# A change to a kernel

A Trainium2 kernel in raw Bass. Each change is traced through the code before it is run; then its result is given, and at the end why.

## The inputs

From the reference program:

~~~python
D_MODEL = 1024
BATCH = 1
SEQ = 512
DEPTH = 2
DEC_BATCH = 8
DEC_SEQ = 4
PAST_LEN = 256
PAGE_SIZE = 128
PLE_DIM = 256
GLA_HEADS = 4
GLA_DK = 64
GLA_DV = 128
GLA_RANK = 16
GLA_GATE_NORM = 16.0
MLSTM_HEADS = 4
MLSTM_DQK = 64
MLSTM_DV = 128
MLSTM_FGATE_BIAS = 3.0
DIFF_HEADS = 4
DIFF_DQK = 64
DIFF_DV = 2 * DIFF_DQK
ROT_DIM = DIFF_DQK // 4
ROPE_THETA = 500000.0
Q_BLOCK = 128
CHUNK = 64
D_FF = -(-8 * D_MODEL // (3 * 256)) * 256
EPS = 1e-6
N_BRANCH = 3
GLA_VW = GLA_HEADS * GLA_DV
MLSTM_VW = MLSTM_HEADS * MLSTM_DV
DIFF_VW = DIFF_HEADS * DIFF_DV
MIX_V = GLA_VW + MLSTM_VW + DIFF_VW
IN_SPLITS = (GLA_HEADS * GLA_DK, GLA_HEADS * GLA_DK, GLA_VW, GLA_VW, GLA_RANK,
             MLSTM_HEADS * MLSTM_DQK, MLSTM_HEADS * MLSTM_DQK, MLSTM_VW, MLSTM_VW, 2 * MLSTM_HEADS,
             2 * DIFF_HEADS * DIFF_DQK, 2 * DIFF_HEADS * DIFF_DQK, DIFF_VW)
D_IN = sum(IN_SPLITS)
kernel_name = 'hybrid_gla_mlstm_diffattn_decode_step'
~~~

The reference program's inputs, by name, type and shape:

~~~text
x_prompt: float32 [1, 512, 1024]
x_sample: float32 [8, 4, 1024]
cache_k: float32 [2, 20, 128, 8, 64]
cache_v: float32 [2, 20, 128, 4, 128]
state_gla: float32 [2, 8, 4, 64, 128]
state_mlstm_c: float32 [2, 8, 4, 64, 128]
state_mlstm_n: float32 [2, 8, 4, 64]
state_mlstm_m: float32 [2, 8, 4]
page_table: int32 [8, 2]
p_prompt: float32 [2, 1, 512, 256]
p_sample: float32 [2, 8, 4, 256]
g_mix: float32 [2, 1024]
w_in: float32 [2, 1024, 4632]
w_gla_gk: float32 [2, 16, 256]
b_gla_gk: float32 [2, 256]
g_gla_norm: float32 [2, 128]
b_mlstm_if: float32 [2, 8]
g_mlstm_norm: float32 [2, 128]
diff_lambda: float32 [2, 4, 64]
g_diff_norm: float32 [2, 128]
w_branch: float32 [2, 1536, 1024]
w_gate: float32 [2, 1024, 3072]
w_out: float32 [2, 1024, 1024]
g_ffn: float32 [2, 1024]
w_ffn_gate: float32 [2, 1024, 2816]
w_ffn_up: float32 [2, 1024, 2816]
w_ffn_down: float32 [2, 2816, 1024]
g_ple: float32 [2, 1024]
w_ple_gate: float32 [2, 1024, 1024]
w_ple_proj: float32 [2, 256, 1024]
g_final: float32 [1024]
~~~

## The kernel

This version passes the check below. Parts that the changes do not touch are left out, as marked.

~~~python
from contextlib import ExitStack
import concourse.bass as bass
from concourse import mybir
F32 = mybir.dt.float32
F32R = mybir.dt.float32r
I32 = mybir.dt.int32
ALU = mybir.AluOpType
ACT = mybir.ActivationFunctionType
AX = mybir.AxisListType
P = 128
D = 1024
KD = D // P
SEQ, DEC_BATCH, DEC_SEQ = 512, 8, 4
NS = DEC_BATCH * DEC_SEQ
T = SEQ + NS
# ... lines 16 to 19 left out
PAGE, PAGES = 128, 2
# ... lines 21 to 30 left out
COL_GLA, COL_LR, COL_ML, COL_IF, COL_DF = 0, 1536, 1552, 3088, 3096
RAW, SPLIT = 4, 2
# ... lines 33 to 41 left out
class Between:
    def __init__(self, piece, total):
        self.piece, self.total, self.n = piece, total, 0
    def __call__(self, count=1):
        for _ in range(min(count, self.total - self.n)):
            self.piece(self.n)
            self.n = self.n + 1
    def rest(self):
        self(self.total - self.n)
def halves(ap):
    return ap.rearrange("p (h n) -> p h n", h=2)
def program(nc, a, c, o):
    ctx = ExitStack()
    with ctx:
# ... lines 56 to 96 left out
        gains = fixed.put("gains", [P, 3, KD])
# ... lines 98 to 130 left out
        A = a_A.again().put("A", [P, 8, T])
        B = a_H.again().put("B", [P, 8, T])
# ... lines 133 to 187 left out
        u_g = t.put("u_g", [P, 2, T])
# ... lines 189 to 214 left out
        def signals(names):
            new = [ctx.enter_context(nc.semaphore(n)) for n in names.split()]
            sems.extend(new)
            return new
        s.const_in, s.io_in, s.io_turned, s.io_copied, s.io_out = signals(
            "const_in io_in io_turned io_copied io_out")
        s.par_in, s.greset_in, s.rreset_in, s.trig_in, s.gst_in, s.mst_in = signals(
            "par_in greset_in rreset_in trig_in gst_in mst_in")
        s.mn_in, s.ptok_in = signals(
            "mn_in ptok_in")
        s.w_in0, s.w_in1, s.w_in2, s.w_in3, s.wh_split, s.wl_split = signals(
            "w_in0 w_in1 w_in2 w_in3 wh_split wl_split")
# ... lines 227 to 246 left out
        s.ml_ab, s.ml_ln, s.ml_f, s.ml_rows, s.ml_ex, s.ml_col_ps = signals(
            "ml_ab ml_ln ml_f ml_rows ml_ex ml_col_ps")
        s.ml_col, s.ml_wi_ps, s.ml_wi, s.ml_kw, s.ml_d_ps, s.ml_d = signals(
            "ml_col ml_wi_ps ml_wi ml_kw ml_d_ps ml_d")
        s.ml_s_ps, s.ml_sd, s.ml_e_ps = signals(
            "ml_s_ps ml_sd ml_e_ps")
        s.ml_n_ps, s.ml_den_ps, s.ml_ad, s.ml_o, s.ml_c_ps, s.ml_c = signals(
            "ml_n_ps ml_den_ps ml_ad ml_o ml_c_ps ml_c")
        s.ml_qn, s.ml_kwm_ready = signals(
            "ml_qn ml_kwm_ready")
        s.rope_ps, s.rope_done, s.lam_sum, s.lam_exp, s.lam_ready = signals(
            "rope_ps rope_done lam_sum lam_exp lam_ready")
        s.sc_ps, s.nm_ready, s.e_ready, s.w_ready, s.wt_ps, s.wt_copied = signals(
            "sc_ps nm_ready e_ready w_ready wt_ps wt_copied")
        s.pv_ps, s.pv_copied = signals(
            "pv_ps pv_copied")
        s.page0, s.page1, s.vpage0, s.vpage1, s.vpage2, s.vpage3 = signals(
            "page0 page1 vpage0 vpage1 vpage2 vpage3")
        s.v_used, s.kt_copied, s.qbd_ready, s.ss_ps, s.ss_nm, s.ss_e = signals(
            "v_used kt_copied qbd_ready ss_ps ss_nm ss_e")
# ... lines 267 to 273 stand in the diff
            "p_ps p_copied ph_ready pl_ready")
        s.f_lin, s.f_silu, s.f_hid, s.fh_ready, s.fl_ready, s.e_lin = signals(
            "f_lin f_silu f_hid fh_ready fl_ready e_lin")
        [s.e_sig] = signals("e_sig")
        s.act_step, s.dve_step, s.y_ps, s.y_ready = signals(
            "act_step dve_step y_ps y_ready")
        s.w_in = [s.w_in0, s.w_in1, s.w_in2, s.w_in3]
# ... lines 281 to 318 left out
        CHUNK, OUT, cc, oo = {}, {}, 0, 0
# ... lines 320 to 325 left out
        def load_chunk(sp, n, view, src):
            if n >= RAW:
                sp.wait_ge(s.wl_split, n - (RAW - 1))
            sp.dma_start(view(raw[n % RAW]), src).then_inc(s.w_in[n % RAW], 16)
        def high_chunk(act, n, kb=KD):
            act.wait_ge(s.w_in[n % RAW], w_count(n, 0, 4))
            if n >= SPLIT:
                act.wait_ge(s.chunk_done, n - (SPLIT - 1))
            act.activation(wH[n % SPLIT][:, 0:kb, :], raw[n % RAW][:, 0:kb, :], ACT.Copy).then_inc(s.wh_split, 1)
        def low_chunk(pool, n, kb=KD):
            pool.wait_ge(s.wh_split, n + 1)
            pool.tensor_tensor(wL[n % SPLIT][:, 0:kb, :], raw[n % RAW][:, 0:kb, :], wH[n % SPLIT][:, 0:kb, :].bitcast(F32),
                               ALU.subtract).then_inc(s.wl_split, 1)
        def both_loop(pool, name, count=12, per=4):
            base = CHUNK[name]
            with pool.Fori(0, count // per) as i:
                for j in range(per):
                    n = base + j
                    pool.wait_ge(s.w_in[n % RAW], w_count(n, i, per))
                    pool.wait_ge(s.chunk_done, n + per * i - (SPLIT - 1))
                    pool.tensor_tensor(wH[n % SPLIT][:, :, :], raw[n % RAW][:, :, :],
                                       ones[:, 0:1].unsqueeze(1).to_broadcast([P, KD, P]), ALU.mult).then_inc(s.wh_split, 1)
                    pool.wait_ge(s.wh_split, n + 1 + per * i)
                    pool.tensor_tensor(wL[n % SPLIT][:, :, :], raw[n % RAW][:, :, :], wH[n % SPLIT][:, :, :].bitcast(F32),
                                       ALU.subtract).then_inc(s.wl_split, 1)
        def w_count(slot_chunk, i, per):
            slot = slot_chunk % RAW
            more = 48 if slot == CHUNK["small"] % RAW and slot_chunk >= CHUNK["small"] else 0
            return 16 * (slot_chunk // RAW + 1) + more + 16 * (per // RAW) * i
        def load_loop(sp, name, count, kb, source, per=4, first=0):
            base = CHUNK[name]
            def turn(i, start):
                for j in range(per):
                    n = base + j + per * i
                    if start + j >= RAW:
# ... lines 361 to 372 stand in the diff
                high_chunk(act, n)
            with act.Fori(1, count // per) as i:
                for j in range(per):
                    n = base + j
                    act.wait_ge(s.w_in[n % RAW], w_count(n, i, per))
                    act.wait_ge(s.chunk_done, n + per * i - (SPLIT - 1))
                    act.activation(wH[n % SPLIT][:, :, :], raw[n % RAW][:, :, :], ACT.Copy).then_inc(s.wh_split, 1)
        def low_loop(pool, name, count, kb, per=4):
            base = CHUNK[name]
            with pool.Fori(0, count // per) as i:
                for j in range(per):
                    n = base + j
                    pool.wait_ge(s.wh_split, n + 1 + per * i)
                    pool.tensor_tensor(wL[n % SPLIT][:, 0:kb(j), :], raw[n % RAW][:, 0:kb(j), :],
                                       wH[n % SPLIT][:, 0:kb(j), :].bitcast(F32), ALU.subtract).then_inc(s.wl_split, 1)
        def blocks_product(pe, n, slot, hi, lo, blocks, start, stop):
            for at, (wk, xk) in enumerate(blocks):
                for w, x in ((wH, hi), (wH, lo), (wL, hi)):
                    for half in range(2):
                        mm = pe.matmul(G[:, slot, half, 0:HALF], w[n % SPLIT][:, wk, :],
# ... lines 393 to 396 left out
        def panel_chunk(pe, n, out, hi, lo, i=0, per=0, before=None):
            pe.wait_ge(s.wl_split, n + 1 + per * i)
            if out >= 2 or per:
                pe.wait_ge(s.out_taken, out - 1 + per * i)
# ... lines 401 to 408 left out
        def panel_piece(pe, name, at):
            j, part = at // 4, at % 4
            n, out = CHUNK[name] + j, OUT[name] + j
            if part == 0:
                pe.wait_ge(s.wl_split, n + 1)
# ... lines 414 to 418 left out
        def panel_loop(pe, name, count, hi, lo, first=0, per=4):
            base, out = CHUNK[name], OUT[name]
# ... lines 421 to 425 left out
        def x_high(act, n, k, sq, gain, h_ready=None):
            if h_ready is not None:
                act.wait_ge(h_ready, k + 1)
            act.activation(xH[:, k, :], h[:, k, :], ACT.Copy, scale=gain[:, k:k + 1]).then_inc(s.xh_ready, 1)
# ... lines 430 to 437 left out
        def norm_factor(act, step, n):
            act.wait_ge(s.stat_ps, n + 1)
            step(act.activation(halves(rB[:, :]), M01, ACT.Ln, scale=1.0 / D, bias=epsc[:, 0:1]))
            act.activation(rB[:, :], rB[:, :], ACT.Exp, scale=-0.5).then_inc(s.r_ready, 1)
# ... lines 442 to 466 left out
        def branch_pe(pe, b, fill):
            for hd in range(HEADS):
                fill(1)
# ... lines 470 to 476 left out
        def branch_act(act, step, b, gate):
            if gate is not None:
                func, src = gate
# ... lines 480 to 482 left out
            for hd in range(HEADS):
                act.wait_ge(s.bn_ps, b * HEADS + hd + 1)
                act.activation(halves(rO[b][:, hd, :]), M01, ACT.Ln, scale=1.0 / DV,
                               bias=epsc[:, 0:1]).then_inc(s.bn_ln, 1)
            act.wait_ge(s.bn_ln, (b + 1) * HEADS)
# ... lines 488 to 494 stand in the diff
            if gate is not None:
                step(ins)
# ... lines 497 to 502 stand in the diff
        def take(dve, out, dst):
            dve.wait_ge(s.chunk_done, out + 1)
            dve.tensor_tensor(halves(dst), out2(out % 2), halves(rB[:, :]), ALU.mult).then_inc(s.out_taken, 1)
        def merge_chunks(b):
            n = CHUNK[f"merge{b}"]
            for q in range(KD // 2):
                yield n + 3 * q, "gate", 2 * q
                yield n + 3 * q + 1, "gate", 2 * q + 1
                yield n + 3 * q + 2, "branch", 2 * q
# ... lines 512 to 515 left out
        with nc.Fori(0, DEPTH) as layer:
            def at(x):
                return x[bass.ds(layer, 1)]
            with nc.Block() as block:
# ... lines 520 to 526 stand in the diff
                    for j in range(2):
                        sp.dma_start(bif[32 + 32 * j:32 + 32 * j + HEADS, :],
                                     at(a["b_mlstm_if"])[:, HEADS * j:HEADS * (j + 1)].rearrange("o p -> p o")).then_inc(s.par_in, 16)
                    sp.dma_start(wgk[:, :], at(a["w_gla_gk"]).rearrange("o r e -> (o r) e")).then_inc(s.par_in, 16)
                    sp.dma_start(lamv[:, :, :], at(a["diff_lambda"]).partition_broadcast(P).rearrange("p o r d -> p (o r) d")
# ... lines 532 to 539 stand in the diff
                    for at_col, col in ((0, COL_LR), (32, COL_IF), (64, COL_IF + HEADS), (96, COL_IF)):
                        sp.dma_start(raw[n % RAW][:, :, at_col:at_col + 32], win[:, :, col:col + 32]).then_inc(s.w_in[n % RAW], 16)
                    sp.dma_start(spill, h[:, :, :]).then_inc(s.spilled, 16)
# ... lines 543 to 546 left out
                    load_loop(sp, "ml", 12, lambda j: KD, lambda i, j: win[:, :, bass.ds(COL_ML + 4 * P * i + P * j, P)])
# ... lines 548 to 552 left out
                    load_df = Between(lambda j: load_chunk(sp, CHUNK["df"] + j, lambda r: r[:, :, :],
                                                           win[:, :, COL_DF + P * j:COL_DF + P * (j + 1)]), 12)
# ... lines 555 to 637 left out
                    load_loop(sp, "down", 4 * KD, lambda j: DOWN_K[j % 4][1],
                              lambda i, j: fd[:, DOWN_K[j % 4][0]:DOWN_K[j % 4][0] + DOWN_K[j % 4][1], bass.ds(2 * P * i + P * (j // 4), P)], per=8)
                    pg = at(a["w_ple_gate"]).rearrange("o (k p) e -> p (o k) e", p=P)
                    pp = at(a["w_ple_proj"]).rearrange("o (k p) e -> p (o k) e", p=P)
                    for q in range(2):
                        load_chunk(sp, CHUNK["ple"] + q, lambda r: r[:, :, :].rearrange("p (k o) n -> p k (o n)", k=KP),
                                   pp[:, :, 4 * P * q:4 * P * (q + 1)])
                    for m in range(KD):
                        load_chunk(sp, CHUNK["ple"] + 2 + m, lambda r: r[:, :, :], pg[:, :, P * m:P * (m + 1)])
# ... lines 647 to 649 left out
                    sp.wait_ge(s.kstore, 16 * 5)
                @block.gpsimd
# ... lines 652 to 660 stand in the diff
                    for n in range(10):
                        low_chunk(pool, CHUNK["ple"] + n)
                def gla_act(act, step):
                    to_tokens_act(act, TOK["gv"], lambda i, n: gv[0:n, i, :, :], HEADS * DV, HEADS)
                    for m in range(2):
# ... lines 666 to 670 left out
                        step(act.activation(g_az[:, :], g_az[:, :], ACT.Exp, scale=-1.0))
                        act.activation(g_az[:, :], g_az[:, :], ACT.Ln, bias=1.0).then_inc(s.gz_ln, 1)
                    act.wait_ge(s.g_b_ready, 2)
                    act.activation(g_E[:, :, :], g_b[:, :, :], ACT.Exp, scale=1.0 / 16).then_inc(s.g_e, 1)
                    act.wait_ge(s.g_qg, 1)
                    act.activation(g_E[:, :, :], g_b[:, :, :], ACT.Exp, scale=-1.0 / 16).then_inc(s.g_e, 1)
                    act.wait_ge(s.g_kg, 2)
                    act.activation(g_E[:, :, :], g_b[:, :, :], ACT.Exp, scale=1.0 / 16).then_inc(s.g_e, 1)
# ... lines 679 to 690 left out
                def gla_dve(dve, step):
                    def ml_out(n):
                        if n == 0:
                            dve.wait_ge(s.spilled, 16)
                        take(dve, OUT["ml"] + n, B[:, n, :] if n < 4 else mvf[:, n - 4, :] if n < 8 else B[:, n - 4, :])
                    taken = Between(ml_out, 12)
# ... lines 697 to 706 left out
                    for m in range(2):
# ... lines 708 to 715 left out
                        dve.tensor_tensor_scan(g_b[:, m, :], g_reset[:, :], g_E[:, m, :], 0.0, ALU.mult,
                                               ALU.add).then_inc(s.g_b_ready, 1)
# ... lines 718 to 730 left out
                    dve.tensor_tensor(g_kg[:, :, :], A[:, 2:4, :], g_E[:, :, :], ALU.mult).then_inc(s.g_kg, 1)
# ... lines 732 to 740 left out
                    dve.tensor_tensor(A[:, 2:4, :], A[:, 2:4, :], g_E[:, :, :], ALU.mult).then_inc(s.g_kd, 1)
# ... lines 742 to 754 left out
                    for n in range(NCH):
# ... lines 756 to 765 left out
                        step(dve.scalar_tensor_tensor(out=g_S[:, n, 0, :], in0=g_S[:, n - 1, 0, :], scalar=g_dec[:, 0, n:n + 1],
                                                      in1=ps[:, 0, :], op0=ALU.mult, op1=ALU.add))
                        dve.scalar_tensor_tensor(out=g_S[:, n, 1, :], in0=g_S[:, n - 1, 1, :], scalar=g_dec[:, 1, n:n + 1],
                                                 in1=ps[:, 1, :], op0=ALU.mult, op1=ALU.add).then_inc(s.g_s, 1)
# ... lines 770 to 774 left out
                    for b in range(DEC_BATCH):
# ... lines 776 to 778 left out
                        step(dve.scalar_tensor_tensor(out=g_Sin[:, b, 0, :], in0=g_Sin[:, b, 0, :], scalar=g_dec[:, 0, n:n + 1],
                                                      in1=ps[:, 0, :], op0=ALU.mult, op1=ALU.add))
                        dve.scalar_tensor_tensor(out=g_Sin[:, b, 1, :], in0=g_Sin[:, b, 1, :], scalar=g_dec[:, 1, n:n + 1],
                                                 in1=ps[:, 1, :], op0=ALU.mult, op1=ALU.add).then_inc(s.g_s, 1)
# ... lines 783 to 789 stand in the diff
                    pe.wait_ge(s.out_taken, 13)
                    for m in range(2):
                        if m:
                            fill(4)
                            pe.wait_ge(s.gz_min, 2)
                            pe.wait_ge(s.gz_abs, 1)
                        for half in range(2):
# ... lines 797 to 803 stand in the diff
                    pe.wait_ge(s.tok_copied, TOK["kd"] + 5)
                    def scores(i):
# ... lines 806 to 812 left out
                    for n in range(NCH):
# ... lines 814 to 816 left out
                        fill(1)
# ... lines 818 to 870 left out
                    pe.wait_ge(s.out_taken, OUT["ml"] + 12)
                    to_tokens_pe(pe, TOK["mv"], [mvf[:, m, :] for m in range(4)])
                    to_tokens_pe(pe, TOK["mk"], [B[:, 2 + m, :] for m in range(2)])
                def mlstm_act(act, step):
# ... lines 875 to 881 left out
                    act.activation(r_en[:, :], r_m[:, :], ACT.Exp, scale=-1.0).then_inc(s.ml_ex, 1)
                    for i, n in enumerate(TILES):
# ... lines 884 to 887 left out
                        for hd in range(HEADS):
                            act.activation(m_D[0:n, hd * n:(hd + 1) * n], M[0:n, 0, hd * n:(hd + 1) * n], ACT.Exp, scale=-1.0,
# ... lines 890 to 896 left out
                    branch_act(act, step, 1, (ACT.Sigmoid, B[:, 4:8, :]))
                def mlstm_dve(dve, step):
                    def df_out(n):
                        if n == 0:
# ... lines 901 to 906 stand in the diff
                    dve.sem_inc(s.ml_rows, 1)
                    taken()
                    step(dve.tensor_scalar(r_F[:, :], r_m[:, :], 0.0, None, ALU.min))
                    dve.wait_ge(s.ml_ln, 1)
                    step(dve.tensor_tensor(r_m[:, :], r_F[:, :], r_en[:, :], ALU.subtract))
# ... lines 912 to 918 stand in the diff
                    for b in range(DEC_BATCH):
                        t0 = SEQ + b * DEC_SEQ
                        step(dve.tensor_tensor_scan(r_g[:, t0:t0 + DEC_SEQ], r_d[:, t0:t0 + DEC_SEQ], r_a[:, t0:t0 + DEC_SEQ],
                                                    m_in[:, b:b + 1], ALU.add, ALU.max))
                    step(dve.tensor_tensor(r_m[:, :], r_F[:, :], r_g[:, :], ALU.add))
# ... lines 924 to 935 left out
                    taken()
# ... lines 937 to 961 left out
                    taken()
# ... lines 963 to 969 left out
                    for i, n in enumerate(TILES):
                        w = HEADS * n
                        if i and n == P:
                            if i > 1:
                                dve.wait_ge(s.ml_den_ps, i)
                            for p in range(2):
                                ins = dve.tensor_scalar(m_qnz[:, 2 * p:2 * p + 2, :], m_qwz[:, 2 * p:2 * p + 2, i * P:(i + 1) * P],
                                                        m_C[:, (i - 1) % 2, p, DV:DV + 1], None, ALU.mult)
# ... lines 978 to 984 stand in the diff
                        if i:
# ... lines 986 to 988 left out
                        if n == P:
# ... lines 990 to 993 left out
                            else:
                                for p in range(2):
                                    ins = dve.scalar_tensor_tensor(out=m_C[:, i % 2, p, :], in0=m_C[:, (i - 1) % 2, p, :],
                                                                   scalar=m_dec[:, p, i:i + 1], in1=ps[:, p, :],
                                                                   op0=ALU.mult, op1=ALU.add)
# ... lines 999 to 1005 left out
                        step(dve.reciprocal(m_ad[:, 0:w], m_ad[:, 0:w]))
                        dve.wait_ge(s.ml_n_ps, i + 1)
                        dve.tensor_tensor(oraw[1][:, :, i * P:i * P + n], M[:, 2, 0:w].rearrange("p (h t) -> p h t", h=HEADS),
                                          m_ad[:, 0:w].rearrange("p (h t) -> p h t", h=HEADS), ALU.mult).then_inc(s.ml_o, 1)
# ... lines 1010 to 1016 stand in the diff
                        ps = M[:, b % 2, 0:2 * (DV + 1)].rearrange("p (q v) -> p q v", q=2)
                        for p in range(2):
                            ins = dve.scalar_tensor_tensor(out=m_Cin[:, b, p, :], in0=m_Cin[:, b, p, :], scalar=m_dec[:, p, n:n + 1],
                                                           in1=ps[:, p, :], op0=ALU.mult, op1=ALU.add)
                            if p == 0:
                                step(ins)
# ... lines 1023 to 1034 stand in the diff
                        for j, row in enumerate((r_a, r_d)):
                            mm = pe.matmul(M[0:n, 0, 8 * i + 4 * j:8 * i + 4 * j + 4], row[:, i * P:i * P + n], ident[0:HEADS, 0:HEADS],
                                           start=True, stop=True)
                    mm.then_inc(s.ml_col_ps, 1)
                    fill(1)
# ... lines 1040 to 1045 left out
                    fill(4)
# ... lines 1047 to 1110 left out
                    fill(2)
                    pe.wait_ge(s.ml_kwm_ready, 1)
                    pe.wait_ge(s.ml_o, 5)
                    for b in range(DEC_BATCH):
# ... lines 1115 to 1120 left out
                        mm.then_inc(s.ml_c_ps, 1)
                        fill(1)
# ... lines 1123 to 1129 stand in the diff
                    for i, n in enumerate(TILES):
                        act.wait_ge(s.tok_ps, TOK["dk"] + i + 1)
# ... lines 1132 to 1139 stand in the diff
                        if n:
                            act.wait_ge(s.w_ready, n)
                        for m in range(2):
                            act.activation(d_e[:, m, 0:width], M[:, m, 0:width], ACT.Exp, bias=d_nm[:, m:m + 1],
# ... lines 1144 to 1150 left out
                    for n in range(PT * HEADS + 1):
                        if n < PT * HEADS:
# ... lines 1153 to 1183 stand in the diff
                    step(dve.tensor_tensor(ghead[:, 2:3], ghead[:, 2:3], lamc[:, 1:2], ALU.mult))
                    step(dve.scalar_tensor_tensor(out=lam[:, 6:7], in0=sign[:, 1:2], scalar=lam[:, 5:6], in1=sign[:, 0:1],
                                                  op0=ALU.mult, op1=ALU.add))
                    dve.wait_ge(s.trig_in, 32)
                    for n in range(8):
# ... lines 1189 to 1194 left out
                        step(dve.tensor_tensor(C[:, n, :], C[:, n, :], d_t1[:, :], ALU.add))
                        dve.sem_inc(s.rope_done, 1)
                        if n in (5, 7):
                            outputs()
# ... lines 1199 to 1212 left out
                    def weights(n):
# ... lines 1214 to 1220 left out
                        dve.scalar_tensor_tensor(out=d_w[:, 0:width], in0=d_e[:, 1, 0:width], scalar=d_rc[:, 1:2],
                                                 in1=d_w[:, 0:width], op0=ALU.mult, op1=ALU.add).then_inc(s.w_ready, 1)
# ... lines 1223 to 1234 left out
                    for g in range(2):
                        outputs(3 + g)
# ... lines 1237 to 1242 left out
                        step(dve.reciprocal(d_rc[:, 0:1], d_l[:, 0:1]))
# ... lines 1244 to 1246 left out
                        for pg in range(PAGES):
                            v = M[:, 1, pg * P:(pg + 1) * P].rearrange("p (j h c t) -> p (j h) t c", j=4, h=HEADS, c=2)
                            step(dve.tensor_reduce(d_wTs[:, pg, :, :, :].rearrange("p j h t -> p (j h) t"), v, AX.X, ALU.add))
                        v = M[0:NS, 1, 2 * P:3 * P].rearrange("p (j h c t) -> p (j h) t c", j=4, h=HEADS, c=2)
                        dve.tensor_reduce(d_wTn[:, :, :, :].rearrange("p j h t -> p (j h) t"), v, AX.X, ALU.add).then_inc(s.st_red, 1)
                        outputs(2)
                        dve.wait_ge(s.sp_ps, g + 1)
# ... lines 1254 to 1261 stand in the diff
                    for n in range(8):
                        if n >= 2:
                            fill(1)
# ... lines 1265 to 1271 left out
                    fill(6)
# ... lines 1273 to 1284 left out
                    def turn(n):
                        i = n // HEADS
                        fill(2)
                        pe.wait_ge(s.w_ready, n + 1)
                        pe.wait_ge(s.tok_copied, TOK["dk"] + 5)
                        if n:
                            pe.wait_ge(s.wt_copied, n)
                        for j in range(i + 1):
                            mm = pe.transpose(M[:, 2, j * P:(j + 1) * P], d_w[:, j * P:(j + 1) * P], ident[:, :])
                        mm.then_inc(s.wt_ps, 1)
# ... lines 1295 to 1313 left out
                    for g in range(2):
                        if g:
                            pe.wait_ge(s.sp_copied, g)
                        for j in range(4):
# ... lines 1318 to 1326 left out
                            pe.wait_ge(s.tok_copied, TOK["page"] + PAGES * (b + 1))
# ... lines 1328 to 1339 left out
                        for pg in range(PAGES):
                            pe.transpose(M[:, 1, pg * P:(pg + 1) * P], d_es[:, pg * P:(pg + 1) * P], ident[:, :])
                        pe.transpose(M[0:NS, 1, 2 * P:3 * P], d_es[:, 2 * P:2 * P + NS], ident[:, :]).then_inc(s.st_ps, 1)
                        fill(1)
                        pe.wait_ge(s.st_red, g + 1)
                        base = 2 * PAGE + NS
                        for hd in range(HEADS):
                            pe.matmul(M[:, 0, base + 16 * hd:base + 16 * (hd + 1)], dv[0:NS, PT, hd, :], d_wTn[:, :, hd, :],
                                      start=(hd == 0), stop=False, skip_group_check=True)
                        for j in range(4):
                            for pg in range(PAGES):
                                n = PAGES * (4 * g + j) + pg
                                pe.wait_ge(s.vpage[n % 2], 16 * (n // 2 + 1))
                                if pg:
                                    fill(1)
                                for hd in range(HEADS):
                                    c0 = base + 16 * hd + DEC_SEQ * j
                                    mm = pe.matmul(M[:, 0, c0:c0 + DEC_SEQ], d_V[:, n % 2, hd * DV:(hd + 1) * DV],
                                                   d_wTs[:, pg, j, hd, :], start=False, stop=(j == 3 and pg == 1),
# ... lines 1359 to 1375 stand in the diff
                    done, u = KD * b + m, u_g[:, m % 2, :]
                    if kind < 2:
                        if at == 0 and b == 0:
                            dve.wait_ge(s.tok_copied, TOK["dv"] + 5)
                        dve.wait_ge(s.chunk_done, n + kind + 1)
                        if done >= 2:
                            dve.wait_ge(s.u_mul, done - 1)
                        dve.tensor_tensor(halves(u), out2(out % 2), halves(rB[:, :]), ALU.mult).then_inc(s.u_lin, 1)
                        dve.wait_ge(s.u_lin, done + 1)
# ... lines 1385 to 1392 stand in the diff
                        dve.wait_ge(s.chunk_done, n + 3)
                    if b == 0:
                        step(dve.tensor_tensor(halves(MG[:, m, :]), out2(out % 2), halves(u), ALU.mult))
                        dve.sem_inc(s.out_taken, 1)
                        dve.sem_inc(s.u_mul, 1)
                    else:
                        step(dve.tensor_tensor(halves(u), out2(out % 2), halves(u), ALU.mult))
                        dve.sem_inc(s.out_taken, 1)
                        dve.tensor_tensor(MG[:, m, :], MG[:, m, :], u, ALU.add).then_inc(s.mg_ready, 1)
                        dve.wait_ge(s.mg_ready, KD * (b - 1) + m + 1)
                        dve.sem_inc(s.u_mul, 1)
                def merge_piece(pe, b, at):
                    c, part = at // 4, at % 4
                    q, kind = c // 3, c % 3
                    n, out = CHUNK[f"merge{b}"] + c, OUT[f"merge{b}"] + 4 * q
                    if part == 0:
                        pe.wait_ge(s.wl_split, n + 1)
                    if at == 8:
                        pe.wait_ge(s.bn_l, b + 1)
                    if kind < 2:
                        out += kind
                        blocks = [(2 * part, 2 * part), (2 * part + 1, 2 * part + 1)]
                        begin, end, hi, lo = part == 0, part == 3, xH, xL
                    else:
                        o, part = part // 2, part % 2
                        out += 2 + o
                        blocks = [(2 * k + o, k) for k in (2 * part, 2 * part + 1)]
                        begin, end, hi, lo = part == 0, part == 1, oH[b], oL[b]
                    if begin:
                        pe.wait_ge(s.out_taken, out - 1)
                    mm = blocks_product(pe, n, out % 2, hi, lo, blocks, begin, end)
                    if end:
                        mm.then_inc(s.first_done if kind == 2 and o == 0 else s.chunk_done, 1)
                def merged_act(act):
                    act.wait_ge(s.chunk_done, CHUNK["merge2"])
# ... lines 1428 to 1431 left out
                    act.dma_start(h[:, :, :], spill).then_inc(s.h_back, 16)
# ... lines 1433 to 1436 left out
                def add_to_h(dve, n, name, sem, gain, per=1):
                    if n == 1:
                        dve.wait_ge(s.h_back, 16)
                    for m in range(KD):
                        dve.wait_ge(s.chunk_done, CHUNK[name] + per * (m + 1))
                        dve.tensor_tensor(halves(h[:, m, :]), out2((OUT[name] + m) % 2), halves(h[:, m, :]), ALU.add).then_inc(sem, 1)
# ... lines 1443 to 1466 left out
                def ffn_act(act):
                    base = CHUNK["ffn"]
                    def high(j, i):
                        n = base + j
                        act.wait_ge(s.w_in[n % RAW], w_count(n, i, 4))
                        act.wait_ge(s.chunk_done, n + 4 * i - (SPLIT - 1))
                        act.activation(wH[n % SPLIT][:, :, :], raw[n % RAW][:, :, :], ACT.Copy).then_inc(s.wh_split, 1)
# ... lines 1474 to 1497 left out
                def ffn_dve(dve):
                    base, out = CHUNK["ffn"], OUT["ffn"]
                    def unit(u, at):
                        dve.wait_ge(s.chunk_done, base + 2 * at + 1)
# ... lines 1502 to 1504 left out
                        dve.wait_ge(s.chunk_done, base + 2 * at + 2)
# ... lines 1506 to 1526 left out
                def ple_act(act):
                    base = CHUNK["ple"]
                    for at in range(2, 2 + KD + 2):
# ... lines 1530 to 1532 left out
                        if m >= 0:
                            act.wait_ge(s.e_lin, m + 1)
                            act.activation(e_g[:, m % 2, :], e_g[:, m % 2, :], ACT.Sigmoid).then_inc(s.e_sig, 1)
# ... lines 1536 to 1541 left out
                def ple_dve(dve, step):
                    out = OUT["ple"]
                    for m in range(KD + 1):
                        if m < KD:
                            dve.wait_ge(s.chunk_done, CHUNK["ple"] + 2 + m + 1)
                            if m >= 2:
                                dve.wait_ge(s.e_mul, m - 1)
# ... lines 1549 to 1551 left out
                        if m:
                            u = m - 1
                            dve.wait_ge(s.e_sig, u + 1)
                            dve.tensor_tensor(e_p[:, u, :], e_p[:, u, :], e_g[:, u % 2, :], ALU.mult).then_inc(s.e_mul, 1)
                            dve.wait_ge(s.e_mul, u + 1)
                            dve.tensor_tensor(h[:, u, :], h[:, u, :], e_p[:, u, :], ALU.add).then_inc(s.h_ple, 1)
                def proj_pe(pe):
                    for q in range(2):
                        n = CHUNK["ple"] + q
                        pe.wait_ge(s.wl_split, n + 1)
# ... lines 1562 to 1568 left out
                def down_pe(pe):
                    def output(m, i, per):
                        for j, (k0, kb) in enumerate(DOWN_K):
                            n = CHUNK["down"] + 4 * m + j
                            pe.wait_ge(s.wl_split, n + 1 + 4 * per * i)
                            if j == 0:
                                pe.wait_ge(s.out_taken, OUT["down"] + m - 1 + per * i)
# ... lines 1576 to 1581 left out
                    with pe.Fori(1, KD // 2) as i:
# ... lines 1583 to 1589 left out
                            if not odd:
                                output(1, i, 2)
# ... lines 1592 to 1598 stand in the diff
                        x_high(act, 0, k, sq0, gains[:, 0, :])
# ... lines 1600 to 1610 stand in the diff
                            high_chunk(act, CHUNK["out"] + SPLIT + m)
                        else:
                            high_chunk(act, CHUNK["ffn"] + m - (KD - SPLIT))
                        x_high(act, 1, m, sq1, gains[:, 1, :], s.h_mix)
                    norm_factor(act, step, 1)
                    ffn_act(act)
                    for n in range(SPLIT, 4 * KD + SPLIT):
                        if n < 4 * KD:
                            high_chunk(act, CHUNK["down"] + n, DOWN_K[n % 4][1])
                        else:
                            high_chunk(act, CHUNK["ple"] + n - 4 * KD)
                        if n % 4 == 1 and n > SPLIT:
                            x_high(act, 2, n // 4 - 1, sq2, gains[:, 2, :], s.h_ffn)
# ... lines 1624 to 1626 left out
                def _(pe):
# ... lines 1628 to 1631 left out
                    panel_chunk(pe, 0, 0, xH, xL, before=x_and_stat)
                    stat(pe, 0, KD - 1, sq0)
# ... lines 1634 to 1646 stand in the diff
                        stat(pe, 1, m - 1, sq1)
                    panel_chunk(pe, CHUNK["ffn"], OUT["ffn"], xH, xL, before=x_there(pe, 1))
                    stat(pe, 1, KD - 1, sq1)
                    stats_done(pe, 1)
                    panel_chunk(pe, CHUNK["ffn"] + 1, OUT["ffn"] + 1, xH, xL)
# ... lines 1652 to 1658 left out
                    for m in range(KD):
                        panel_chunk(pe, CHUNK["ple"] + 2 + m, OUT["ple"] + KD + m, xH, xL, before=x_there(pe, 2) if m == 0 else None)
# ... lines 1661 to 1676 stand in the diff
                    ffn_dve(dve)
                    add_to_h(dve, 2, "down", s.h_ffn, gains[:, 2, :], 4)
# ... lines 1679 to 1794 left out
~~~

## The check

Each version is built for the chip and then run in the instruction-level simulator with its race detector on. The run must end, and the outputs must be finite and agree with the reference within bounds. A version can fail by a data race, a semaphore race, a deadlock, NaN or inf, wrong values, a read of memory that it has not written, or a refusal by the build. The simulator fills memory that was never written with NaN and refuses most reads of bytes that still belong to an earlier tile. The race detector takes semaphore waits and drains, with what follows from them, as order. Queue order serves between TensorE's matmuls and transposes, except in the row-tile case below; on another engine it does not order a compute instruction's write after an earlier compute instruction's read, whatever the distance. It also counts as data races, when nothing orders them, two engines on one PSUM bank and 32-partition quadrant, reads included; two matmuls from different row tiles of one tiling mode into one bank and quadrant; and two Pool instructions in which different Q7 cores both read or both write the same 16 partitions, the cores being counted from each operand's start partition. A wait on an engine's compute instruction covers its earlier compute instructions. Most reads of SBUF or PSUM bytes last written under another tensor's name are refused, padding included.

## Change 1, to the kernel above

~~~diff
--- before.py
+++ after.py
@@ -267,7 +267,7 @@
         s.ss_w, s.st_ps, s.st_red, s.sp_ps, s.sp_copied = signals(
             "ss_w st_ps st_red sp_ps sp_copied")
         s.first_done, s.proj_done, s.proj_taken = signals("first_done proj_done proj_taken")
-        s.e_mul, s.spilled, s.h_back = signals("e_mul spilled h_back")
+        s.e_mul, s.spilled, s.h_back, s.gain_in = signals("e_mul spilled h_back gain_in")
         s.u_lin, s.u_sig, s.u_mul, s.mg_ready, s.mh_ready, s.ml_split = signals(
             "u_lin u_sig u_mul mg_ready mh_ready ml_split")
         s.p_ps, s.p_copied, s.ph_ready, s.pl_ready = signals(
@@ -361,12 +361,8 @@
                         sp.wait_ge(s.wl_split, n - (RAW - 1))
                     k = kb(j)
                     sp.dma_start(raw[(base + j) % RAW][:, 0:k, :], source(i, j)).then_inc(s.w_in[(base + j) % RAW], 16)
-            lead = 1 if base < RAW else 0
-            if lead:
-                turn(0, base)
-            if count // per > lead:
-                with sp.Fori(lead, count // per) as i:
-                    turn(i, RAW)
+            with sp.Fori(1 if base < RAW else 0, count // per) as i:
+                turn(i, RAW)
         def high_loop(act, name, count, per=4):
             base = CHUNK[name]
             for n in range(base + SPLIT, base + per):
@@ -488,7 +484,8 @@
             act.activation(rO[b][:, :, :], rO[b][:, :, :], ACT.Exp, scale=-0.5).then_inc(s.bn_r, 1)
             act.wait_ge(s.bn_o, b + 1)
             act.activation(oH[b][:, :, :], oraw[b][:, :, :], ACT.Copy).then_inc(s.bn_h, 1)
-        def branch_dve(dve, step, b, gate):
+        def branch_dve(dve, step, b, gate, between):
+            between()
             dve.wait_ge(s.bn_r, b + 1)
             ins = dve.scalar_tensor_tensor(out=oraw[b][:, :, :], in0=oraw[b][:, :, :], scalar=ghead[:, b:b + 1],
                                            in1=rO[b][:, :, :], op0=ALU.mult, op1=ALU.mult)
@@ -497,6 +494,7 @@
                 dve.wait_ge(s.bn_gate, b + 1)
                 ins = dve.tensor_tensor(oraw[b][:, :, :], oraw[b][:, :, :], gate, ALU.mult)
             ins.then_inc(s.bn_o, 1)
+            between()
             dve.wait_ge(s.bn_h, b + 1)
             dve.tensor_tensor(oL[b][:, :, :], oraw[b][:, :, :], oH[b][:, :, :].bitcast(F32),
                               ALU.subtract).then_inc(s.bn_l, 1)
@@ -520,7 +518,10 @@
                 @block.sync
                 def _(sp):
                     for j, n in enumerate(("g_mix", "g_ffn", "g_ple")):
-                        sp.dma_start(gains[:, j, :], at(a[n]).rearrange("o (k p) -> p (o k)", p=P)).then_inc(s.par_in, 16)
+                        sp.dma_start(gains[:, j, :], at(a[n]).rearrange("o (k p) -> p (o k)", p=P)).then_inc(s.gain_in, 16)
+                    win = at(a["w_in"]).rearrange("o (k p) e -> p (o k) e", p=P)
+                    for j in range(4):
+                        load_chunk(sp, CHUNK["gla"] + j, lambda r: r[:, :, :], win[:, :, COL_GLA + P * j:COL_GLA + P * (j + 1)])
                     for j, n in enumerate(("g_gla_norm", "g_mlstm_norm", "g_diff_norm")):
                         sp.dma_start(ghead[:, j:j + 1], at(a[n]).rearrange("o p -> p o")).then_inc(s.par_in, 16)
                     sp.dma_start(bgk[:, :], at(a["b_gla_gk"]).rearrange("o (k p) -> p (o k)", p=P)).then_inc(s.par_in, 16)
@@ -532,8 +533,6 @@
                                  ).then_inc(s.par_in, 16)
                     sp.dma_start(lamc[:, :], at(c["lamc"]).rearrange("o p n -> (o p) n")).then_inc(s.par_in, 16)
                     sp.dma_start(m_in[:, :], at(a["state_mlstm_m"]).rearrange("o b h -> h (o b)")).then_inc(s.par_in, 16)
-                    PARS = 16 * 13
-                    win = at(a["w_in"]).rearrange("o (k p) e -> p (o k) e", p=P)
                     load_loop(sp, "gla", 12, lambda j: KD, lambda i, j: win[:, :, bass.ds(COL_GLA + 4 * P * i + P * j, P)])
                     n = CHUNK["small"]
                     sp.wait_ge(s.wl_split, n - (RAW - 1))
@@ -652,9 +651,8 @@
                 def _(pool):
                     low_loop(pool, "gla", 12, lambda j: KD)
                     low_loop(pool, "small", 1, lambda j: KD, per=1)
-                    for name in ("ml", "df", "merge0", "merge1"):
+                    for name in ("ml", "df", "merge0", "merge1", "merge2"):
                         both_loop(pool, name)
-                    low_loop(pool, "merge2", 12, lambda j: KD)
                     low_loop(pool, "out", 8, lambda j: KD)
                     low_loop(pool, "ffn", 2 * KF, lambda j: KD)
                     low_loop(pool, "down", 4 * KD, lambda j: DOWN_K[j % 4][1], per=8)
@@ -783,7 +781,6 @@
                         if b % 2:
                             taken()
                     taken.rest()
-                    branch_dve(dve, step, 0, A[:, 4:8, :])
                 def gla_pe(pe, fill):
                     pe.wait_ge(s.out_taken, 12)
                     to_tokens_pe(pe, TOK["gv"], [gvf[:, m, :] for m in range(4)])
@@ -797,7 +794,7 @@
                             mm = pe.matmul(M[:, half, 0:HALF], wgk[:, m * P:(m + 1) * P], small[0:RANK, half * HALF:(half + 1) * HALF],
                                            start=True, stop=True)
                         mm.then_inc(s.gz_ps, 1)
-                    fill(13)
+                    fill(14)
                     pe.wait_ge(s.g_kd, 1)
                     to_tokens_pe(pe, TOK["kd"], [A[:, 2 + m, :] for m in range(2)])
                     fill(1)
@@ -901,6 +898,7 @@
                             dve.wait_ge(s.gstore, 32)
                         take(dve, OUT["df"] + n, C[:, n, :] if n < 8 else dvf[:, n - 8, :])
                     taken = Between(df_out, 12)
+                    branch_dve(dve, step, 0, A[:, 4:8, :], taken)
                     step(dve.memset(mv[:, :, :, DV:DV + 1], 1.0))
                     step(dve.tensor_scalar(r_a[:, :], small[32:32 + HEADS, :], bif[32:32 + HEADS, 0:1], None, ALU.add))
                     step(dve.tensor_scalar(r_m[:, :], small[64:64 + HEADS, :], bif[64:64 + HEADS, 0:1], None, ALU.add))
@@ -912,7 +910,6 @@
                     dve.wait_ge(s.rreset_in, 16)
                     step(dve.tensor_tensor_scan(r_F[:, :], r_reset[:, :], r_m[:, :], 0.0, ALU.mult, ALU.add))
                     step(dve.tensor_tensor(r_a[:, :], r_a[:, :], r_F[:, :], ALU.subtract))
-                    taken()
                     step(dve.memset(r_d[:, :], 0.0))
                     step(dve.tensor_copy(r_d[:, P:SEQ:P], r_F[:, P - 1:SEQ - P:P]))
                     step(dve.tensor_tensor_scan(r_g[:, 0:SEQ], r_d[:, 0:SEQ], r_a[:, 0:SEQ], 0.0, ALU.add, ALU.max))
@@ -978,7 +975,7 @@
                                 if p == 0:
                                     step(ins)
                             ins.then_inc(s.ml_qn, 1)
-                        if i < 3:
+                        if i in (0, 2):
                             taken()
                         dve.wait_ge(s.ml_s_ps, i + 1)
                         dve.wait_ge(s.ml_d, HEADS * (i + 1))
@@ -1010,7 +1007,7 @@
                     dve.tensor_tensor(m_kwm[:, :, :], m_kw[0:NS, PT, :, :].rearrange("p h d -> p (h d)").unsqueeze(1).to_broadcast(
                         [NS, DEC_BATCH, HEADS * DK]), seqm[:, :].unsqueeze(2).to_broadcast([NS, DEC_BATCH, HEADS * DK]),
                         ALU.mult).then_inc(s.ml_kwm_ready, 1)
-                    taken()
+                    taken(2)
                     for b in range(DEC_BATCH):
                         n = PT + b
                         dve.wait_ge(s.ml_c_ps, n + 1)
@@ -1023,12 +1020,12 @@
                         ins.then_inc(s.ml_c, 1)
                         if b % 4 == 3:
                             taken()
-                    branch_dve(dve, step, 1, B[:, 4:8, :])
+                    branch_dve(dve, step, 1, B[:, 4:8, :], taken)
                     taken.rest()
                 def mlstm_pe(pe, fill):
                     fill(3)
                     branch_pe(pe, 0, fill)
-                    fill(12)
+                    fill(14)
                     pe.wait_ge(s.ml_ex, 1)
                     pe.wait_ge(s.tok_copied, TOK["mk"] + 5)
                     for i, n in enumerate(TILES):
@@ -1123,7 +1120,7 @@
                     fill(2)
                     branch_pe(pe, 1, fill)
                     fill.rest()
-                def attention_act(act, step):
+                def attention_act(act, step, gates):
                     act.wait_ge(s.lam_sum, 1)
                     act.activation(lam[:, 2:4], lam[:, 0:2], ACT.Exp).then_inc(s.lam_exp, 1)
                     to_tokens_act(act, TOK["dv"], lambda i, n: dv[0:n, i, :, :], HEADS * DV, HEADS)
@@ -1132,8 +1129,7 @@
                         if i:
                             act.wait_ge(s.kstore, 16 * i)
                         act.activation(d_kout[0:n, :], M[0:n, 2 + (TOK["dk"] + i) % 2, :], ACT.Copy).then_inc(s.tok_copied, 1)
-                    gates = Between(lambda n: gate_exp(act, n // KD, n % KD), 2 * KD)
-                    gates(1)
+                    gates(2)
                     def exps(n):
                         width = P * (n // HEADS + 1)
                         act.wait_ge(s.nm_ready, n + 1)
@@ -1153,31 +1149,29 @@
                             exps(n)
                         if n:
                             turned(n - 1)
-                        if n % 2 or n == 16:
-                            gates(1)
+                        if n % 4 == 3:
+                            gates(2)
                     for g in range(2):
                         for j in range(4 * PAGES):
                             n = 4 * PAGES * g + j
                             act.wait_ge(s.tok_ps, TOK["page"] + n + 1)
                             if j % PAGES == 0 and n:
                                 act.wait_ge(s.ss_ps, n // PAGES)
-                            if j == 5:
-                                gates(1)
+                            if n == 4 * PAGES + 7:
+                                gates(2)
                             act.activation(d_KT[:, :, (j % PAGES) * PAGE:(j % PAGES + 1) * PAGE],
                                            M[:, 2 + n % 2, :].rearrange("p (h k) -> p h k", h=HEADS), ACT.Copy).then_inc(s.tok_copied, 1)
                         act.wait_ge(s.ss_nm, g + 1)
                         act.activation(d_es[:, :], M[:, 0, 0:2 * PAGE + NS], ACT.Exp, bias=d_nm[:, 0:1],
                                        accum_out=d_l[:, 0:1]).then_inc(s.ss_e, 1)
-                        gates(1)
-                    gates.rest()
+                        gates(2)
                     act.wait_ge(s.sp_copied, 2)
                     branch_act(act, step, 2, None)
-                def attention_dve(dve, step):
+                def attention_dve(dve, step, outputs):
                     for j in range(2):
                         step(dve.tensor_tensor(lamp[:, :], lamv[:, 2 * j, :], lamv[:, 2 * j + 1, :], ALU.mult))
                         step(dve.tensor_reduce(lam[:, j:j + 1], lamp[:, :], AX.X, ALU.add))
                     dve.sem_inc(s.lam_sum, 1)
-                    outputs = Between(lambda n: merge_output(dve, step, n // 16, n % 16), 32)
                     dve.wait_ge(s.lam_exp, 1)
                     step(dve.tensor_tensor(lam[:, 4:5], lam[:, 3:4], lam[:, 2:3], ALU.subtract))
                     step(dve.tensor_tensor(lam[:, 5:6], lam[:, 4:5], lamc[:, 0:1], ALU.subtract))
@@ -1254,8 +1248,8 @@
                         dve.tensor_copy(oraw[2][:, :, SEQ + 16 * g:SEQ + 16 * (g + 1)],
                                         M[:, 0, 2 * PAGE + NS:2 * PAGE + NS + 64].rearrange("p (h t) -> p h t", h=HEADS)
                                         ).then_inc(s.sp_copied, 1)
-                    outputs.rest()
-                    branch_dve(dve, step, 2, None)
+                    outputs(2 * 16 - outputs.n)
+                    branch_dve(dve, step, 2, None, outputs)
                 def attention_pe(pe, fill):
                     pe.wait_ge(s.out_taken, OUT["df"] + 12)
                     to_tokens_pe(pe, TOK["dv"], [dvf[:, m, :] for m in range(4)])
@@ -1359,17 +1353,11 @@
                                                    skip_group_check=True)
                                 mm.then_inc(s.v_used, 1)
                         pe.matmul(M[0:1, 1, 500:502], ones[:, 0:1], ones[:, 0:2], start=True, stop=True).then_inc(s.sp_ps, 1)
-                    fill.rest()
+                    fill(2 * 48 - fill.n)
                     branch_pe(pe, 2, fill)
-                def gate_exp(act, b, m):
+                def gate_sigmoid(act, b, m):
                     act.wait_ge(s.u_lin, KD * b + m + 1)
-                    act.activation(u_g[:, m % 2, :], u_g[:, m % 2, :], ACT.Exp, scale=-1.0).then_inc(s.u_sig, 1)
-                def merge_act(act):
-                    kinds = list(merge_chunks(2))
-                    for at in range(len(kinds) + SPLIT):
-                        high_chunk(act, CHUNK["merge2"] + at)
-                        if at >= SPLIT and kinds[at - SPLIT][1] == "gate":
-                            gate_exp(act, 2, kinds[at - SPLIT][2])
+                    act.activation(u_g[:, m % 2, :], u_g[:, m % 2, :], ACT.Sigmoid).then_inc(s.u_sig, 1)
                 def merge_output(dve, step, b, at):
                     q, kind = at // 4, at % 4
                     n, out, m = CHUNK[f"merge{b}"] + 3 * q, OUT[f"merge{b}"] + at, 2 * q + kind % 2
@@ -1385,8 +1373,6 @@
                         dve.sem_inc(s.out_taken, 1)
                         return
                     dve.wait_ge(s.u_sig, done + 1)
-                    step(dve.tensor_scalar(u, u, 1.0, None, ALU.add))
-                    step(dve.reciprocal(u, u))
                     if kind == 2:
                         dve.wait_ge(s.first_done, done // 2 + 1)
                     else:
@@ -1592,7 +1578,7 @@
                 @block.scalar
                 def _(act):
                     step = Steps(act, s.act_step)
-                    act.wait_ge(s.par_in, 16 * 13)
+                    act.wait_ge(s.gain_in, 16 * 3)
                     high_chunk(act, 0)
                     high_chunk(act, 1)
                     for k in range(KD):
@@ -1600,11 +1586,16 @@
                     norm_factor(act, step, 0)
                     high_loop(act, "gla", 12)
                     high_chunk(act, CHUNK["small"])
+                    act.wait_ge(s.par_in, 16 * 10)
                     gla_act(act, step)
                     mlstm_act(act, step)
-                    attention_act(act, step)
+                    gates = Between(lambda n: gate_sigmoid(act, n // KD, n % KD), 3 * KD)
+                    attention_act(act, step, gates)
+                    gates(2)
                     embed_act(act)
-                    merge_act(act)
+                    gates.rest()
+                    for j in range(SPLIT):
+                        high_chunk(act, CHUNK["out"] + j)
                     merged_act(act)
                     for m in range(KD):
                         if m < KD - SPLIT:
@@ -1634,13 +1625,15 @@
                     stats_done(pe, 0)
                     panel_chunk(pe, 1, 1, xH, xL)
                     panel_loop(pe, "gla", 12, xH, xL, 2)
+                    pe.wait_ge(s.par_in, 16 * 10)
                     panel_chunk(pe, CHUNK["small"], OUT["small"], xH, xL)
                     gla_pe(pe, Between(lambda n: panel_piece(pe, "ml", n), 48))
                     mlstm_pe(pe, Between(lambda n: panel_piece(pe, "df", n), 48))
-                    attention_pe(pe, Between(lambda n: merge_piece(pe, n // 48, n % 48), 96))
+                    fill = Between(lambda n: merge_piece(pe, n // 48, n % 48), 3 * 48)
+                    attention_pe(pe, fill)
+                    fill(4)
                     embed_pe(pe)
-                    for at_piece in range(48):
-                        merge_piece(pe, 2, at_piece)
+                    fill.rest()
                     panel_chunk(pe, CHUNK["out"], OUT["out"], mH, mL, before=lambda k: pe.wait_ge(s.ml_split, k + 1))
                     for m in range(1, KD):
                         panel_chunk(pe, CHUNK["out"] + m, OUT["out"] + m, mH, mL)
@@ -1661,16 +1654,17 @@
                 @block.vector
                 def _(dve):
                     step = Steps(dve, s.dve_step)
-                    dve.wait_ge(s.par_in, 16 * 13)
+                    dve.wait_ge(s.gain_in, 16 * 3)
                     for k in range(KD):
                         x_low(dve, 0, k, gains[:, 0, :])
+                    dve.wait_ge(s.par_in, 16 * 10)
                     dve.wait_ge(s.r_ready, 1)
                     gla_dve(dve, step)
                     mlstm_dve(dve, step)
-                    attention_dve(dve, step)
+                    outputs = Between(lambda n: merge_output(dve, step, n // 16, n % 16), 48)
+                    attention_dve(dve, step, outputs)
                     embed_dve(dve, step)
-                    for n in range(16):
-                        merge_output(dve, step, 2, n)
+                    outputs.rest()
                     merged_dve(dve)
                     add_to_h(dve, 1, "out", s.h_mix, gains[:, 1, :])
                     dve.wait_ge(s.r_ready, 2)
~~~

### Trace

1. Hunks in order.
 - Semaphore `gain_in` is added through `signals`.
 - `load_loop` loses its lead turn.
 - `branch_dve` takes a `between` callback, called twice.
 - SP sends the gains on `gain_in`, then chunks 0..3 into `raw[0..3]`, then the other parameters on `par_in`. `PARS` goes.
 - Pool: `merge2` moves from `low_loop` to `both_loop` (`wH`, `wL`, `wh_split`, `wl_split`).
 - `branch_dve(…, 0, …)` moves from GLA to mLSTM. `taken` and `fill` counts shift.
 - Gates: counts change, Exp becomes Sigmoid, and the add and reciprocal on `u` go.
 - `merge_act` goes. ScalarE now calls `high_chunk` on `CHUNK["out"] + j` after `gates.rest()`.
 - `outputs` and the PE `fill` now cover three branches. ScalarE and VectorE waits become `gain_in` 48 and `par_in` 160, and PE gets a new wait on `par_in` 160.

2. Parameter counts. Old `par_in`: 3 gains, 3 ghead, bgk, 2 bif, wgk, lamv, lamc, m_in = 13. New: 10 on `par_in`, 3 on `gain_in`. The waits 16*10 and 16*3 are the full totals, so a partial DMA increment cannot pass them. `wgk` is read by PE only after its own `pe.wait_ge(s.par_in, 16 * 10)`. VectorE's `x_low` and ScalarE's `x_high` read `gains` after 48. `bgk`, `bif`, `m_in` and `lamv` come after 160. Closed by those waits.

3. Loads. The four `load_chunk` calls have n < RAW, so they have no wait and put 16 on each `w_in`. The loop then has i = 1, 2: chunks 4..11, first wait `wl_split >= 1`, last `>= 8`. Other loops have base >= RAW and start at 0, as formerly. Columns COL_GLA + 128*j match. Each slot's count is unchanged, so `w_count` holds.

4. Sigmoid. Formerly Exp(-x), +1, reciprocal; now Sigmoid(x): the same value. `u_g` is SBUF and fp32. The next VectorE reader waits `u_sig >= done + 1`.

5. Gate counts on ScalarE: 2 at the start, 2 each at n = 3, 7, 11, 15 (10), 2 after g=0 (12), 2 at n = 15 of the pages (14), 2 after g=1 (16). Then `gates(2)` gives 18, and the rest 6. Total 24 = 3*KD.

6. Could branch 2 deadlock? VectorE reaches output 32, which needs merge2 chunk 0, pieces 0..3. PE does `fill(2 * 48 - fill.n)`, then `branch_pe` fills one piece per head, so four. Output 33 needs pieces 4..7, given by `fill(4)` before `embed_pe`. Piece 8 waits `bn_l >= 3`, which comes at the end of `branch_dve`, and PE reaches it only in the last `fill.rest()`. ScalarE's gates 17 and 18 need `u_lin` 18, that is output 33. No cycle there.

7. Branch 0 in the mLSTM part. The first `between()` takes df chunk 0: `fill(3)` plus the first head's `fill(1)` complete its 4 pieces. The second takes chunk 1, 8 pieces: 3 + 4 + part of `fill(14)`. In all 21 pieces precede `ml_ex`. Piece 20 opens chunk 5 and needs 4 chunks taken: two in the branch, one after `ml_rows`, and one after lines 924 to 935, which are left out. Whether that fourth take needs PE first cannot be read off.

8. Who increments `wh_split`, and in what order? Formerly `merge1` highs came from Pool and `merge2` plus two `out` highs from ScalarE. At that old handover ScalarE had passed `branch_act(2)`, whose `bn_ps` waits follow `fill.rest()` on PE, hence the last merge1 chunk. All Pool increments were complete by then.

9. The new handover is merge2 on Pool to `out` on ScalarE. Let N = CHUNK["out"]; merge2 is N-12..N-1.
 - Pool for chunk N-1: waits its `w_in`, then `chunk_done >= N-2`; writes `wH[(N-1)%2]` with `.then_inc(s.wh_split, 1)` (N-1 becomes N); waits `wh_split >= N`; then reads that `wH`.
 - ScalarE for chunk N: waits `w_in[N % RAW]`, then `chunk_done >= N - (SPLIT - 1)` = N-1; then increments `wh_split`.

10. Does `chunk_done >= N-1` imply that Pool has split chunk N-1? The count N-1 covers chunks 0..N-2. A gate chunk increments once at its end; a branch chunk increments `first_done` for o=0 and `chunk_done` for o=1. So the wait covers merge2 chunk index 10 only. PE consumed that one after `wl_split >= N-1`, which covers Pool's work up to N-2, not N-1.

11. Does another ScalarE wait close it? `gates.rest()` ends with m = 7 of branch 2: `u_lin >= 24`. Its producer is output 45 (q=3, kind=1), which waits `dve.wait_ge(s.chunk_done, n + kind + 1)` with n = merge2+9, so index 10 again. The load of chunk N into its slot waits `wl_split >= N-3`, covering chunks up to N-4. Neither reaches chunk N-1. `merged_act` waits later chunks only after the two `high_chunk` calls.

12. Consequence: with `wh_split` at N-1, either Pool's own increment for N-1 or ScalarE's for N can raise it to N. Pool's wait `wh_split >= N` can therefore be met by the wrong one, before Pool's high write has landed. With typical times Pool may well finish first, since it starts a chunk earlier, so values would come out right, yet no order stands behind it.

13. The second call, N+1, waits `chunk_done >= N`, which covers N-1, so it is ordered. The act-to-pool handover from small to ml is also ordered: Pool's small low waits `wh_split >= small+1` first. The single bad spot is chunk N against N-1.

14. Weighing: the unseen pacing in step 7 could at worst stall, but nothing printed shows a cycle. The `wh_split` handover is open on every schedule as far as order goes. A data race on `wH` would be only its consequence, since the wait still nominally guards that read. The forecast is a semaphore race on `wh_split` at the merge2-to-out handover.

Verdict before the run: it fails with a semaphore race (chance of passing: 7 in 100).

### Result

The version failed with a semaphore race.

~~~text
SemaphoreRace: Activation (I-2536) increments semaphore 117:wh_split from 73 to 74 and is not ordered after Pool (I-1932)'s wait for it >= 73, which can be met by Pool (I-1928) (incremented it to 73) and also by this update: on hardware the wait may pass after either.
~~~

## Trying a fix

Steps 9 to 12 found this fault. With N = 73, Pool I-1928 raises `wh_split` to 73 for chunk 72; I-1932 is Pool's wait before the low part. Activation I-2536 is ScalarE's high part of chunk 73, raising 73 to 74 unordered after that wait.

~~~diff
--- before.py
+++ after.py
@@ -1595,4 +1595,5 @@
                     embed_act(act)
                     gates.rest()
+                    act.wait_ge(s.wl_split, CHUNK["out"])
                     for j in range(SPLIT):
                         high_chunk(act, CHUNK["out"] + j)
~~~

`wl_split` reaches 73 only when Pool's low part of chunk 72 is done, hence after I-1932. ScalarE's increment then follows that wait. Pool's next `wl_split` increment needs `wh_split` 74, so the new wait has one producer. Chunk 72 needs chunks up to 70 consumed and nothing later from ScalarE, so no cycle appears. The remaining risk is a hidden fault after this point, in the output projection or the second layer. Chance of passing: 87 in 100.

The patched version passed the check.

The run confirms that the added order removes the reported race and that the run still ends with agreeing values; the patched version was not run on a chip. The patch cures the fault and keeps all of the change. It gives up the overlap of ScalarE's first `out` high with Pool's last `merge2` low. A wait on `wh_split` for the same count would keep that overlap. No other printed handover needs mending.

## Why change 1 failed

The rule behind the message, for `wait_ge` and increments that are all of 1, as here: an increment that a wait does not count must be ordered after that wait or after the increments that it counts.

Before the change, `merge_act` did the highs of `merge2` and the first two of `out`, and Pool's `low_loop` only waited, so one engine made all these increments.

On a chip ScalarE's increment could satisfy Pool's wait early (not run). Both Pool instructions use the same partitions per Q7 core. The Trainium skill's GPSIMD Engine Reference demands a wait where a different core wrote; here the same core wrote, so harm is unclear.

The trace in hindsight. The verdict before the run was right. Steps 9 to 12 decided it, and their figures recount: output 45 waits `chunk_done` 72, and the load of chunk 73 waits `wl_split` 70.

Step 13 holds: the second call waits `chunk_done` 73, which implies `wl_split` 73. The gate counts of step 5 recount to 18 and 24.

Step 7 rested on left-out lines for the fourth take. The patched version, with the same pacing, ends, which settles in the simulator that no deadlock arises there or in step 6.

To carry over. When one engine takes over a semaphore's increments of 1 from another and the waits are `wait_ge`, check at the handover that its first increment is ordered after each wait that does not count it, or after the increments that this wait counts. Here a consumer count that lagged by one chunk gave neither order.
